# A change to a kernel

A Trainium2 kernel in raw Bass. Each change is traced through the code before it is run; then its result is given, and at the end why.

## The inputs

From the reference program:

~~~python
D_MODEL = 1024
BATCH = 1
SEQ = 512
DEPTH = 2
N_MIX_HEADS = 16
HEAD_DIM = D_MODEL // N_MIX_HEADS
N_HEADS_DIL = 6
DILATED_PAIRS = ((128, 1), (512, 4), (2048, 16))
N_HEADS_DIFF = 4
DIFF_QK_DIM = HEAD_DIM // 2
N_HEADS_SB = 6
D_MIX = (N_HEADS_DIL + N_HEADS_DIFF + N_HEADS_SB) * HEAD_DIM
IN_SIZES = (N_HEADS_DIL * HEAD_DIM,) * 3 + (N_HEADS_DIFF * 2 * DIFF_QK_DIM,) * 2 + (N_HEADS_DIFF * HEAD_DIM,) + (N_HEADS_SB * HEAD_DIM,) * 3
D_IN = sum(IN_SIZES)
D_FF = 2816
Q_BLOCK = 128
NORM_EPS = 1e-6
N_NORMS = 6
D_MIX_2 = D_MODEL
HG_WIDTH = D_MIX_2 // 2
HG_HEAD_DIM = 128
HG_HEADS = HG_WIDTH // HG_HEAD_DIM
HG_CHUNK = 64
NSA_WIDTH = D_MIX_2 - HG_WIDTH
NSA_HEAD_DIM = 64
NSA_HEADS = NSA_WIDTH // NSA_HEAD_DIM
NSA_KV_GROUPS = 2
NSA_HPG = NSA_HEADS // NSA_KV_GROUPS
CMP_BLOCK = 32
CMP_STRIDE = 16
CMP_HIDDEN = 128
SLC_BLOCK = 64
SLC_TOPK = 16
SLC_LOCAL = 2
WINDOW = 512
Q_BLOCK_2 = 64
N_BUCKETS = 32
MAX_DISTANCE = 128
ALPHA = (2.0 * DEPTH) ** 0.25
def setup_inputs(seed=0):
    out = dict(first_inputs(seed))
    for name, value in second_inputs(seed + 1).items():
        if name != "x":
            out[name + "_2"] = value
    return out
def setup_inputs(seed=0):
    import zlib
    import numpy as np
    out = dict(_drawn_inputs(seed))
    spreads = {}
    factors = {'diff_subln_gain': 3.321,
     'hg_lb_param_2': 4.544,
     'hg_norm_w_2': 8.0,
     'cmp_pos_k_2': 64.0,
     'cmp_pos_v_2': 47.011,
     'rel_bias_2': 8.0}
    for name, (base, spread) in spreads.items():
        noise = np.random.default_rng([zlib.crc32(name.encode()), seed]).standard_normal(out[name].shape)
        drawn = base * np.exp(spread * noise) if base else spread * noise
        out[name] = __import__('jax').numpy.asarray(drawn.astype(out[name].dtype))
    for name, factor in factors.items():
        out[name] = (out[name] * factor).astype(out[name].dtype)
    return out
~~~

## The kernel

This version passes the check below. Parts that the changes do not touch are left out, as marked.

~~~python
from contextlib import ExitStack
import math
import numpy as np
import concourse.bass as bass
from concourse import mybir
F32 = mybir.dt.float32
F32R = mybir.dt.float32r
BF16 = mybir.dt.bfloat16
ALU = mybir.AluOpType
ACT = mybir.ActivationFunctionType
AX_X = mybir.AxisListType.X
P = 128
S = 512
NT = S // P
D = 1024
KD = D // P
FF = 2816
KF = FF // P
DEPTH = 2
NSLOT = 2
WIDE = KD * P
# ... lines 22 to 27 left out
ALPHA = (2.0 * DEPTH) ** 0.25
DIL, DIFF, SB = 6, 4, 6
DH = 64
# ... lines 31 to 33 left out
HG = 4
NSA = 8
# ... lines 36 to 42 left out
        self.tensor, self.width, self.at = tensor, width, 0
# ... lines 44 to 50 left out
def build(nc, t):
    ctx = ExitStack()
    with ctx:
        bank = [ctx.enter_context(nc.psum_tensor(f"bank{i}", [P, 512], F32)) for i in range(8)]
        base = -(-nc.sbuf_base // 64) * 64
        def at(name, floats, shape, dt=F32):
            n = int(np.prod(shape[1:])) * (2 if dt == BF16 else 4)
            assert base + 4 * floats + n <= nc.sbuf_usable_end, name
            return nc.alloc_sbuf_tensor_at(name, shape, dt, offset=base + 4 * floats)
        xT = at("xT", 0, [P, KD, S])
        yT = at("yT", 4096, [P, KD, S])
        hH = at("hH", 8192, [P, KD, S], F32R)
        hL = at("hL", 12288, [P, KD, S], F32R)
# ... lines 64 to 66 left out
        work = at("work", 22528, [P, 3072])
        small = at("small", 25600, [P, 512])
        mats = at("mats", 26112, [P, 7, P])
        matsb = at("matsb", 27008, [P, 2, P], BF16)
        M = 27136
# ... lines 72 to 77 stand in the diff
        aheadL = at("aheadL", M + 2 * KF * S, [P, WIDE], F32R)
        aheadH = at("aheadH", M + 2 * KF * S + WIDE, [P, WIDE], F32R)
        MW = ((nc.sbuf_usable_end - base) // 4 - M - S) // 16 * 16
        spH = at("spH", M + 16 * S, [P, 2, 1280], F32R)
        spL = at("spL", M + 16 * S + 2560, [P, 2, 1280], F32R)
        negR = at("negR", M + MW - 2 * P, [P, 2, P], F32R)
        acc = at("acc", M + MW, [P, S])[:, :]
# ... lines 85 to 87 left out
        def sem(name):
            nsem[name] = ctx.enter_context(nc.semaphore(name))
            return nsem[name]
# ... lines 91 to 93 left out
        slots_done = sem("slots_done")
        xsq_ready = sem("xsq_ready")
        xsq_summed = sem("xsq_summed")
        acc_steps = sem("acc_steps")
# ... lines 98 to 102 left out
        tab_in = sem("tab_in")
# ... lines 104 to 118 left out
        bias_out = ctx.enter_context(nc.semaphore("bias_out"))
# ... lines 120 to 131 left out
        o_taken = sem("o_taken")
# ... lines 133 to 143 left out
        d_rs = sem("d_rs")
        d_out = sem("d_out")
# ... lines 146 to 157 stand in the diff
        var_ready = sem("var_ready")
        sub_ready = sem("sub_ready")
# ... lines 160 to 169 left out
        c_back = sem("c_back")
# ... lines 171 to 178 left out
        dec_exp = sem("dec_exp")
# ... lines 180 to 182 left out
        a_mask = sem("a_mask")
        a_sum = sem("a_sum")
        u_ready = sem("u_ready")
        st_ready = sem("st_ready")
        ho_ready = sem("ho_ready")
        hsq = sem("hsq")
        hsum = sem("hsum")
        hrs = sem("hrs")
        hout = sem("hout")
        hmix = sem("hmix")
# ... lines 193 to 195 left out
        sq = sc.take(2 * S).rearrange("p (b s) -> p b s", b=2)
        lnv = sc.take(S)
        rs = sc.take(S)
        tmp = sc.take(2 * S).rearrange("p (b s) -> p b s", b=2)
# ... lines 200 to 203 left out
        onesD, blk64, negL, ident, negones = (mats[:, i, :] for i in (MEAN, HEAD_MEAN, NEG_FROM, IDENT, NEG1))
        def slot_sem(eng, n, i=0, per=0):
            eng.wait_ge(slot_in[n % NSLOT], i * (16 * per // NSLOT) + 16 * (n // NSLOT + 1))
        def landed(eng, n, i=0, per=0):
# ... lines 208 to 210 left out
        def parts_of(n, per=0):
# ... lines 212 to 216 left out
        def product(eng, out, n, c0, c1, hi, lo, first, last, per=0):
# ... lines 218 to 221 left out
        def load(eng, n, src, width, i=0, per=0):
# ... lines 223 to 241 left out
        def hi(eng, n, width=WIDE, i=0, per=0):
            if n >= total_slots[0]:
                return
            slot_sem(eng, n, i, per)
            if per or (n >= NSLOT and n not in spares and n not in ahead):
                eng.wait_ge(slots_done, i * per + (n - NSLOT + 1))
            eng.activation(parts_of(n, per)[0][:, 0:width], ring[:, n % NSLOT, 0:width], ACT.Copy).then_inc(w_hi, 1)
        def lo(eng, n, width=WIDE, i=0, per=0):
# ... lines 250 to 264 left out
        def add_squares(eng, r, m, i=0, per=0):
# ... lines 266 to 284 left out
        def pe_stat_in(eng, p, columns=False):
# ... lines 286 to 291 left out
        def act_root(eng, q, eps, on=6):
# ... lines 293 to 299 left out
        def act_split(eng, xr, gains, squares, third=None):
# ... lines 301 to 334 left out
        def dve_post(eng, q, n, g, third, h0=None, gains=None, b=None):
# ... lines 336 to 345 left out
        def pair_of(eng, n, h0, banks=(0, 2)):
# ... lines 347 to 359 left out
        def pe_ffn(eng, c, n0, h0, free, stat=None, norm=None):
# ... lines 361 to 413 left out
        def ln_free(q):
            def wait(eng, m, i=0, per=0):
                eng.wait_ge(y_done, i * per + (8 * q + m + 1))
            return wait
        def act_y(eng, r, n1, per_tile, m, i=0, per=0):
# ... lines 419 to 421 left out
        def dve_y(eng, r, m, i=0, per=0):
# ... lines 423 to 431 left out
        def act_silu(eng, c, n0, stat=None, third=False):
# ... lines 433 to 465 left out
        def act_down(eng, n1, take, within=None):
# ... lines 467 to 485 left out
        def act_ffn(eng, c, r, n0, q, third=False):
# ... lines 487 to 520 left out
        def pe_proj_T(eng, n0, a, z, banks, h0=None, stat=None):
# ... lines 522 to 565 left out
        def pe_proj_N(eng, n0, banks, w=512, per=(2, 2, 2, 2), taken=None):
# ... lines 567 to 582 left out
        def dve_proj_N(eng, n0, banks, dst, w=512, slots=4, scale=None):
# ... lines 584 to 594 left out
        PR = 12
# ... lines 596 to 613 left out
        for u, (pair, i) in enumerate(units):
# ... lines 615 to 661 left out
            def mean_square(n):
                if n:
                    eng.wait_ge(p_max, len(maps))
                    eng.wait_ge(p_back, 2 * len(units))
                    z_pair(eng, 0, (0,))
                eng.wait_ge(d_sq, n + 1)
                eng.wait_ge(*((p_max, len(maps)) if n == 0 else (tp_free, 16)))
                eng.matmul(bank[3 + 3 * n][:, :], blk64, dsq, start=True, stop=True).then_inc(d_sum, 1)
# ... lines 670 to 791 left out
        def z_pair(eng, pair, parts=(0, 1, 3, 2)):
# ... lines 793 to 807 left out
        def pe_stick(eng):
            def cum(h):
                for n, b in enumerate(Z_ORDER):
                    eng.wait_ge(z_parts, 8 * h + 2 * n + 2)
                    for a in range(b + 1):
                        c0, c1 = zcols(a, b * P, S)
# ... lines 814 to 842 left out
        def dve_stick(eng):
# ... lines 844 to 847 left out
            def softplus(h, a):
                c0, c1 = zcols(a, a * P, S)
# ... lines 850 to 868 left out
        def act_stick(eng):
            def first(h):
# ... lines 871 to 873 left out
                for a in range(NT):
                    c0, c1 = zcols(a, a * P, S)
# ... lines 876 to 883 left out
            def weights(h):
# ... lines 885 to 887 left out
                for a in range(NT):
                    c0, c1 = zcols(a, a * P, S)
# ... lines 890 to 908 left out
        def tile_end(n0, per, m, before):
            last = m * per + per - 1
            if last % 8 == 7:
                return slots_done, n0 + last // 8 + 1
            return tile_done, before + sum((t * per + per - 1) % 8 != 7 for t in range(m + 1))
        def pe_tile(eng, out, n0, per, m, made, parts_h, parts_l, qs=None):
            for q in range(per) if qs is None else qs:
                slot, pos = divmod(m * per + q, 8)
                if pos == 0:
                    landed(eng, n0 + slot)
                if m < 2 and made[q]:
                    eng.wait_ge(*made[q])
                mm = product(eng, out, n0 + slot, pos * P, (pos + 1) * P, parts_h[q], parts_l[q],
                             q == 0, q == per - 1)
                if pos == 7:
                    mm.then_inc(slots_done, 1)
                elif q == per - 1:
                    mm.then_inc(tile_done, 1)
# ... lines 927 to 929 left out
        def pe_early1(eng, m, qs=None):
# ... lines 931 to 938 left out
        def pe_out1(eng):
            n1 = n_out + A1
# ... lines 941 to 944 left out
        def act_out1(eng):
            for m in range(KD):
                eng.wait_ge(y_done, 8 + m + 3)
                eng.wait_ge(sq_used, 8 + m + 1)
                eng.activation(sq[:, m % 2, :], yT[:, m, :], ACT.Square).then_inc(sq_ready, 1)
                if m in (1, 4, 6):
                    hi(eng, n_out + A1 + 2 + (1, 4, 6).index(m))
        def dve_out1(eng):
            eng.wait_ge(early_out, KD)
            for m in range(KD):
                eng.wait_ge(*tile_end(n_out + A1, B1, m, KD - 1))
                eng.tensor_tensor(yT[:, m, :], bank[4 + m % 2][:, :], early[:, m, :], ALU.add).then_inc(y_done, 1)
# ... lines 957 to 971 stand in the diff
                                 parts_h[kc], parts_l[kc], kc == 0, kc == KD - 1)
                mm.then_inc(slots_done, 1)
            for m in range(KD):
                col(m)
        found = {"slot_in0": 32, "slot_in1": 32, "w_hi": 3, "w_lo": 3, "slots_done": 2, "h_hi": KD, "h_ready": KD,
                 "xsq_ready": KD, "g_free": 2, "sq_used": 2, "y_done": 2}
        def start_layer(block):
            names = sorted(nsem, key=lambda name: nsem[name].num)
            cuts = [0] + [names.index([n for n in names if n in found][k]) for k in (3, 6, 9)] + [len(names)]
            def clear(eng, quarter):
                mine = names[cuts[quarter]:cuts[quarter + 1]]
                first = 0
                for k in range(1, len(mine) + 1):
                    if k == len(mine) or nsem[mine[k]].num != nsem[mine[k - 1]].num + 1:
                        eng.sem_clear(range(nsem[mine[first]].num, nsem[mine[k - 1]].num + 1))
                        first = k
# ... lines 988 to 1067 left out
        FFN_SLOTS = 2 * KF + 3 * KD
        A, B = 2 * KF, 3 * KD
# ... lines 1070 to 1180 left out
        HQ, HGT, NQ, KCM, VCM, KSL, KWI = 0, 4, 8, 12, 13, 14, 15
# ... lines 1182 to 1187 left out
        tab2 = mix[:, forget_at:forget_at + NSA * S].rearrange("p (h s) -> p h s", h=NSA)
# ... lines 1189 to 1193 left out
        gwcol = par[:, 192:193]
        g1, b1, g2, b2 = (small[:, 8 * n:8 * n + 8] for n in range(4))
# ... lines 1196 to 1207 left out
        sc.at = both_at
# ... lines 1209 to 1334 left out
        def act_turn(eng, j):
            eng.wait_ge(slots_done, n_in2 + T2_SLOT[j] + 1)
            p = T2_ORDER[j]
            eng.activation(projT[:, p, :], bank[turn_bank(j)][:, :], ACT.Copy,
                           scale=-DH ** -0.5 if NQ <= p < NQ + 4 else 1.0).then_inc(tp_free, 1)
        def pe_turn(eng, j, kcs=range(KD)):
# ... lines 1341 to 1364 left out
        def act_hgrn_turn(eng):
            for h in range(HG):
# ... lines 1367 to 1369 left out
                eng.activation(kT[:, h, :], bank[K_BANKS[h]][:, :], ACT.Copy).then_inc(k_back, 1)
# ... lines 1371 to 1374 left out
        def dve_hgrn_keys(eng):
            for b in range(3):
# ... lines 1377 to 1382 stand in the diff
            eng.wait_ge(vp_free, 8)
            def decays(u):
                h, b = divmod(u, NT)
                if u:
                    eng.wait_ge(dec_exp, 2 * u)
# ... lines 1388 to 1391 left out
            def scores(u):
# ... lines 1393 to 1395 left out
                if u:
                    eng.wait_ge(a_mask, 2 * u)
# ... lines 1398 to 1400 left out
                eng.matmul(bank[3][:, 3 * P:4 * P], kT[:, h, b * P:(b + 1) * P],
                           projT[:, HQ + h, b * P:(b + 1) * P], start=True, stop=True,
# ... lines 1403 to 1411 stand in the diff
                if b == NT - 1:
                    return
                if b == 0 and h >= 2:
                    eng.wait_ge(hrs, 2 * h - 3)
                n = 3 * h + b
                if n:
                    eng.wait_ge(st_ready, n)
# ... lines 1419 to 1435 left out
            for u in range(HU + 2):
                if u < HU:
# ... lines 1438 to 1440 left out
                    if u >= 7 and u % NT == NT - 1:
                        mean_square(u // NT - 1)
                    update(u)
                if 1 <= u <= HU:
# ... lines 1445 to 1451 stand in the diff
        def act_hgrn(eng):
            for u in range(HU + 4):
                if u < HU:
                    eng.wait_ge(dec_ready, u + 1)
                    if u >= 2:
                        eng.wait_ge(q_dec, 2 * u - 2)
                        eng.wait_ge(k_dec, u - 1)
                        eng.wait_ge(st_ready, (u - 1) // NT * 3 + min((u - 1) % NT, 3))
# ... lines 1460 to 1470 left out
                if (u >= 8 and u % NT == 0) or u == HU + NT - 1:
                    h = min(u // NT - 2, HG - 1) if u < HU + NT - 1 else HG - 1
                    eng.wait_ge(hsum, h + 1)
                    eng.activation(lnv, bank[7][:, :], ACT.Ln, bias=EPS_RMS, scale=D / P).then_inc(hrs, 1)
                    eng.wait_ge(hrs, 2 * h + 1)
# ... lines 1476 to 1481 stand in the diff
                h, b = divmod(u, NT)
                q = projT[:, HQ + h, b * P:(b + 1) * P]
                eng.wait_ge(dec_exp, 2 * u + 2)
                if u >= 2:
                    eng.wait_ge(a_ready, u - 1)
                if u >= 4:
                    eng.wait_ge(ho_ready, u - 3)
# ... lines 1489 to 1504 stand in the diff
                        queries(u + 1)
                    eng.wait_ge(a_ready, u + 1)
                    if u:
                        eng.wait_ge(a_sum, u)
                    for half in range(2):
                        eng.tensor_tensor(AM[:, half * 512:half * 512 + 512], bank[2 + half][:, :],
                                          lmask[:, half * 512:half * 512 + 512], ALU.mult).then_inc(a_mask, 1)
                    if b < NT - 1:
# ... lines 1513 to 1516 left out
                        if b == 0:
                            eng.tensor_copy(ST[:, n % 4, :], bank[7][:, 0:P]).then_inc(st_ready, 1)
                        else:
                            eng.wait_ge(st_ready, n)
                            eng.scalar_tensor_tensor(ST[:, n % 4, :], ST[:, (n - 1) % 4, :],
                                                     E[:, u % 2, 1023:1024], bank[7][:, 0:P],
                                                     ALU.mult, ALU.add).then_inc(st_ready, 1)
                    eng.wait_ge(a_mask, 2 * u + 2)
                    if u >= 2:
# ... lines 1526 to 1532 stand in the diff
                eng.wait_ge(dec_exp, 2 * u + 2)
                if u >= 2:
                    eng.wait_ge(a_ready, u - 1)
                eng.tensor_tensor(KL[:, u % 2, :, :], E[:, u % 2, 0:LEVELS * P].rearrange("p (l s) -> p l s", l=LEVELS),
                                  kT[:, h, b * P:(b + 1) * P].unsqueeze(1).broadcast_to([P, LEVELS, P]),
                                  ALU.mult).then_inc(k_dec, 1)
# ... lines 1539 to 1561 left out
        sc.at = both_at
# ... lines 1563 to 1565 left out
        probC = projT[:, KCM:KCM + 2, :]
        pslot_c = sc.take(4 * P).rearrange("p (r m n) -> p r m n", r=2, m=2)
# ... lines 1568 to 1570 left out
        NU = 4 * NT
        CMP, SLC, WIN = range(3)
# ... lines 1573 to 1578 left out
        def cmp_slot(u, g):
            hp, i = divmod(u, NT)
            at = 64 * (i % 2) + 32 * g
            return pslot_c[:, hp % 2, i // 2, at:at + cw(i)]
        def score_bank(w, g, m):
            if w == CMP:
# ... lines 1585 to 1592 stand in the diff
                for o, (w, g) in enumerate(MADE):
                    lo = g * DH
# ... lines 1595 to 1601 left out
            def turn(u, w):
                i = u % NT
                for g in range(2):
# ... lines 1605 to 1607 left out
                    for j in range(i + 1):
                        mm = eng.transpose(bank[5 + g][:, j * P:(j + 1) * P], pslot[u % 3][:, w - 1, g, j * P:(j + 1) * P],
                                           ident)
# ... lines 1611 to 1624 stand in the diff
                        for g in range(2):
                            lo = g * DH
# ... lines 1627 to 1629 left out
                for i in (0, 2, 1, 3):
                    if i == 1:
                        mm.then_inc(c_half, 1)
                        eng.wait_ge(c_half, hp + 1)
                    for g in range(2):
                        lo, row = g * DH, 64 * (i % 2) + 32 * g
                        mm = eng.matmul(o[lo:lo + DH, i * P:(i + 1) * P], vcmp[row:row + cw(i), 0:DH],
                                        probC[row:row + cw(i), hp % 2, i // 2 * P:(i // 2 + 1) * P], start=False,
# ... lines 1638 to 1654 stand in the diff
            eng.tensor_scalar(g2d, g2d, 1.0, None, ALU.add).then_inc(p_rec, 1)
            eng.wait_ge(p_rec, 1)
            eng.reciprocal(g2d, g2d).then_inc(p_rec, 1)
            eng.wait_ge(p_rec, 2)
# ... lines 1659 to 1665 stand in the diff
                hp, i = divmod(u, NT)
                n, r = (i + 1) * P, u % 3
# ... lines 1668 to 1670 left out
                eng.tensor_tensor(recip[r].rearrange("p (g w) -> p g w", g=2), recip[r].rearrange("p (g w) -> p g w", g=2),
                                  gate[:, i, :].rearrange("p (w g h) -> p g w h", w=3, g=2)[:, :, :, hp],
                                  ALU.mult).then_inc(p_rec, 1)
                eng.wait_ge(p_rec, 2 * u + 5)
                at = 64 * (i % 2)
                both = pslot_c[:, hp % 2, i // 2, at:at + 64].rearrange("p (g n) -> p g n", g=2)[:, :, 0:cw(i)]
                eng.tensor_tensor(both, both, recip[r].rearrange("p (g w) -> p g w", g=2)[:, :, 0:1]
                                  .broadcast_to([P, 2, cw(i)]), ALU.mult).then_inc(c_norm, 1)
                for w in (SLC, WIN):
                    for g in range(2):
                        mine = pslot[r][:, w - 1, g, 0:n]
                        eng.tensor_scalar(mine, mine, recip[r][:, 3 * g + w:3 * g + w + 1], None,
                                          ALU.mult).then_inc(p_norm, 1)
            def back_cmp(hp):
# ... lines 1685 to 1691 stand in the diff
            for u in range(NU + 2):
                if u < NU:
# ... lines 1694 to 1703 stand in the diff
                            if hp >= 2:
                                eng.wait_ge(c_turn, hp - 1)
                        elif u >= 3:
# ... lines 1707 to 1714 stand in the diff
                    take((u - 2) // NT - 1)
            take(NSA // 2 - 1)
        def act_nsa(eng):
            def back(u):
                hp, i = divmod(u, NT)
# ... lines 1720 to 1730 left out
            for u in range(NU + 2):
                if u < NU:
                    i, r = u % NT, u % 3
                    for o, (w, g) in enumerate(READ):
# ... lines 1735 to 1738 left out
                        eng.activation(p, p, ACT.Exp, scale=-1.0, bias=least[r][:, k:k + 1],
                                       accum_out=sums[r][:, k:k + 1]).then_inc(p_exp, 1)
                if u >= 5 and (u - 1) % NT == 0:
# ... lines 1742 to 1747 stand in the diff
                x, y = xT[:, m, :], yT[:, m, :]
# ... lines 1749 to 1775 stand in the diff
                eng.matmul(bank[7][:, :], onesD, sqsum, start=True, stop=False, skip_group_check=True)
            return shift, sums
        def pe_layer_norm(eng, q):
            eng.wait_ge(y_done, 8 * q + 8 + 2)
            eng.matmul(bank[6][:, :], onesD, yT[:, KD - 1, :], start=False, stop=True,
                       skip_group_check=True).then_inc(e_ready, 1)
# ... lines 1782 to 1798 stand in the diff
                eng.tensor_copy(sqsum, bank[SQ_BANK[0]][:, :]).then_inc(c_sum, 1)
# ... lines 1800 to 1826 stand in the diff
                eng.tensor_tensor(yT[:, m, :], yT[:, m, :], bank[6][:, :], ALU.subtract).then_inc(sub_ready, 1)
            def scale(m):
                eng.wait_ge(sub_ready, 8 * q + m + 1)
                eng.scalar_tensor_tensor(yT[:, m, :], yT[:, m, :], g[:, m:m + 1], rs,
                                         ALU.mult, ALU.mult).then_inc(t_ready, 1)
            def low(m):
                eng.wait_ge(h_hi, h0 + m + 1)
                eng.scalar_tensor_tensor(hL[:, m, :], yT[:, m, :], b[:, m:m + 1], hH[:, m, :],
                                         ALU.add, ALU.subtract).then_inc(h_ready, 1)
# ... lines 1836 to 1843 left out
            for m in range(KD):
                if m + 3 < KD:
                    sub(m + 3)
                if m + 1 < KD:
                    scale(m + 1)
# ... lines 1849 to 1855 stand in the diff
        def act_x_scaled(eng):
            eng.activation(yT[:, KD - 1, :], xT[:, KD - 1, :], ACT.Copy, scale=ALPHA).then_inc(x_scaled, 1)
        def act_ln(eng, q, b, third):
            eng.wait_ge(y_done, 8 * q + 8 + 2)
            eng.activation(sq[:, 0, :], yT[:, KD - 1, :], ACT.Square).then_inc(c_sq, 1)
# ... lines 1861 to 1875 left out
        n_out2 = 28
        n_ffn2 = n_out2 + KD
        n_next2 = n_ffn2 + FFN_SLOTS
# ... lines 1879 to 1884 left out
        with nc.Fori(0, DEPTH) as layer:
            with nc.Block() as block:
                @block.sync
                def _(sp):
# ... lines 1889 to 1898 left out
                    sp.dma_start(mix[:, span_at:span_at + 2048], t["table2"]).then_inc(span_in, 16)
                    stream(sp, layer, t["w8_2"], 8, 10, n_in2 + 8, WIDE)
# ... lines 1901 to 1909 stand in the diff
                    slot_sem(sp, n_next2 + 3)
                @block.tensor
                def _(pe):
# ... lines 1913 to 1923 left out
                    pe.wait_ge(k_back, HG)
# ... lines 1925 to 1927 left out
                    pe_proj_N(pe, n_vg, (6, 7, 0, 2), VG, VG_ROWS)
# ... lines 1929 to 1938 stand in the diff
                    pair_of(pe, n_next2, 16)
                @block.scalar
                def _(act):
# ... lines 1942 to 1962 left out
                    for h in range(HG):
                        act.activation(projT[:, HGT + h, :], projT[:, HGT + h, :], ACT.Silu).then_inc(silu_g, 1)
                    act.preload_act_table_set(EXP_LN)
                    act_hi(act, n_in2 + 16, 8)
                    act.wait_ge(vp_free, 12)
# ... lines 1968 to 1978 stand in the diff
                    act_down(act, n_ffn2 + A, lambda m, i, per: None, act_squares)
                    act_ln(act, 1, b2, n_next2 + 2)
                @block.vector
                def _(dve):
# ... lines 1983 to 1992 left out
                    dve_gates(dve)
# ... lines 1994 to 2013 stand in the diff
                    pool_hgrn(pool)
                    los(pool, n_out2 + 2, n_ffn2 + 2)
                    pool_ffn(pool, n_ffn2)
                    lo(pool, n_next2 + 2)
# ... lines 2018 to 2026 left out
def constants():
# ... lines 2028 to 2031 left out
    mult = np.where((dist >= 0) & (count > 0), count, 1)
# ... lines 2033 to 2045 left out
def columns(w):
    k, n = w.shape
    return w.reshape(k // P, P, n // P, P).transpose(2, 1, 0, 3).reshape(n // P, P, k)
# ... lines 2049 to 2060 left out
def split_out(w, k):
    c = columns(w).reshape(KD, P, KD, P).transpose(0, 2, 1, 3)
    return np.concatenate([v.reshape(-1, 8, P, P).transpose(0, 2, 1, 3).reshape(-1, P, WIDE)
                           for v in (c[:, :k], c[:, k:])])
# ... lines 2065 to 2122 left out
def laid_out_2(a, w_in_2, hg_lb_param_2, hg_norm_w_2, cmp_pos_k_2, cmp_w1_k_2, cmp_w2_k_2, cmp_pos_v_2,
# ... lines 2124 to 2132 left out
    order = [h * DH + g * 4 * DH + d for h in range(4) for g in range(2) for d in range(DH)]
    for l in range(DEPTH):
        c = np.cumsum([0, 512, 512, 512, 512, 512] + [128] * 6 + [24])
# ... lines 2136 to 2142 stand in the diff
        for kind, w in (("k", cmp_w1_k_2), ("v", cmp_w1_v_2)):
            w1[kind].append(w[l].reshape(16, 2, DH, P).transpose(1, 2, 0, 3).reshape(P, -1))
        pos = [np.concatenate([p[l].T] * 2, 0) for p in (cmp_pos_k_2, cmp_pos_v_2)]
        par.append(np.concatenate(pos + [cmp_w2_k_2[l], cmp_w2_v_2[l], hg_norm_w_2[l][:, None]], 1))
        ln.append(np.concatenate([by_partition(v[l]) for v in (ln1_g_2, ln1_b_2, ln2_g_2, ln2_b_2)], 1))
# ... lines 2148 to 2154 left out
def kernel(**inputs):
# ... lines 2156 to 2162 left out
    t["bias"] = nc.dram_tensor("bias", (P, NSA, S), F32).ap()
# ... lines 2164 to 2168 left out
~~~

## The check

Each version is built for the chip and then run in the instruction-level simulator with its race detector on. The run must end, and the outputs must be finite and agree with the reference within bounds. A version can fail by a data race, a semaphore race, a deadlock, NaN or inf, wrong values, a read of memory that it has not written, or a refusal by the build. The simulator fills memory that was never written with NaN and refuses most reads of bytes that still belong to an earlier tile.

## Change 1, to the kernel above

~~~diff
--- before.py
+++ after.py
@@ -72,6 +72,7 @@
         guH = at("guH", M, [P, KF, S], F32R)
         guL = at("guL", M + KF * S, [P, KF, S], F32R)
         early = at("early", 8192, [P, KD, S])
+        early_more = at("early_more", 12288, [P, 4, S])
         spareH = at("spareH", M + (2 * KF - 4) * S, [P, WIDE], F32R)
         spareL = at("spareL", M + (2 * KF - 2) * S, [P, WIDE], F32R)
         gfull = at("gfull", M + 2 * KF * S, [P, 2, S])
@@ -146,12 +147,16 @@
         y_done = sem("y_done")
         tile_done = sem("tile_done")
         early_out = sem("early_out")
+        tab_first = sem("tab_first")
+        tab_rest = sem("tab_rest")
         c_ready = sem("c_ready")
         x_scaled = sem("x_scaled")
+        mean_out = sem("mean_out")
+        mean_kept = sem("mean_kept")
+        early_mid = sem("early_mid")
         shift_ready = sem("shift_ready")
         c_sq = sem("c_sq")
         c_sum = sem("c_sum")
-        d_part = sem("d_part")
         e_ready = sem("e_ready")
         e_sq = sem("e_sq")
         v_ready = sem("v_ready")
@@ -957,15 +962,11 @@
                 if m:
                     add_squares(eng, 1, m - 1)
             add_squares(eng, 1, KD - 1)
-        def pe_out(eng, n0, free, made, parts_h, parts_l, norm=None):
+        def pe_out(eng, n0, free, made, parts_h, parts_l):
             def col(m):
                 free(eng, m)
                 landed(eng, n0 + m)
                 for kc in range(KD):
-                    if norm is not None and (m, kc) == (4, 4):
-                        pe_within(norm)[0](eng)
-                    if norm is not None and (m, kc) == (KD - 1, KD - 1):
-                        pe_within(norm)[1](eng)
                     if m == 0 and made[kc]:
                         eng.wait_ge(*made[kc])
                     mm = product(eng, bank[4 + m % 2][:, :], n0 + m, kc * P, (kc + 1) * P,
@@ -1377,6 +1378,7 @@
                 eng.wait_ge(suf_exp, b + 1)
                 eng.tensor_tensor(KDE[:, b, :], KDE[:, b, :], kN[:, b, :], ALU.mult).then_inc(kd_ready, 1)
         HU = HG * NT
+        A_MASKS = 2
         def pe_hgrn(eng):
             eng.wait_ge(suf_exp, 3)
             eng.wait_ge(kd_ready, 3)
@@ -1403,9 +1405,7 @@
                            skip_group_check=True).then_inc(a_ready, 1)
             def mean_square(h):
                 eng.wait_ge(hsq, h + 1)
-                eng.wait_ge(st_ready, min(3 * h + 6, 12))
-                if h == HG - 1:
-                    eng.wait_ge(hrs, 2 * h - 1)
+                eng.wait_ge(st_ready, 3 * h + 6)
                 eng.matmul(bank[7][:, :], onesD, sq[:, h % 2, :], start=True, stop=True).then_inc(hsum, 1)
             def update(u):
                 h, b = divmod(u, NT)
@@ -1445,7 +1445,11 @@
                     output(u - 1)
                 if u < 2 * LATE2:
                     pe_turn(eng, T2_EARLY + u // 2, range(4 * (u % 2), 4 * (u % 2) + 4))
-            mean_square(HG - 1)
+        def pe_hgrn_last(eng):
+            eng.wait_ge(hsq, HG)
+            eng.wait_ge(st_ready, 12)
+            eng.wait_ge(hrs, 2 * HG - 3)
+            eng.matmul(bank[7][:, :], onesD, sq[:, (HG - 1) % 2, :], start=True, stop=True).then_inc(hsum, 1)
         LATE2 = 16 - T2_EARLY
         def late2_done(u):
             return u // 2 - 1 if u % 2 == 0 and 1 <= u // 2 <= LATE2 else None
@@ -1476,6 +1480,12 @@
                     if h:
                         eng.wait_ge(hout, h)
                     eng.activation(rs, lnv, ACT.Exp, scale=-0.5).then_inc(hrs, 1)
+        def dve_head_out(eng, h):
+            eng.wait_ge(hrs, 2 * h + 2)
+            if h >= 2:
+                eng.wait_ge(hmix, 3 * (h - 2) + 1)
+            eng.scalar_tensor_tensor(tmp[:, h % 2, :], bank[4 + h % 2][:, :], gwcol, rs,
+                                     ALU.mult, ALU.mult).then_inc(hout, 1)
         def dve_hgrn(eng):
             eng.wait_ge(k_back, 4)
             def queries(u):
@@ -1489,16 +1499,10 @@
                 eng.tensor_tensor(QR[:, u % 2, :, :], E[:, u % 2, 0:LEVELS * P].rearrange("p (l s) -> p l s", l=LEVELS),
                                   q.unsqueeze(1).broadcast_to([P, LEVELS, P]), ALU.mult).then_inc(q_dec, 1)
                 eng.tensor_tensor(QI[:, u % 4, :], E[:, u % 2, LEVELS * P:8 * P], q, ALU.mult).then_inc(q_dec, 1)
-            def head_out(h):
-                eng.wait_ge(hrs, 2 * h + 2)
-                if h >= 2:
-                    eng.wait_ge(hmix, 3 * (h - 2) + 1)
-                eng.scalar_tensor_tensor(tmp[:, h % 2, :], bank[4 + h % 2][:, :], gwcol, rs,
-                                         ALU.mult, ALU.mult).then_inc(hout, 1)
             queries(0)
             for u in range(HU + 1):
                 if u >= 8 and u % NT == 0:
-                    head_out(u // NT - 2)
+                    dve_head_out(eng, u // NT - 2)
                 if u < HU:
                     h, b = divmod(u, NT)
                     if u + 1 < HU:
@@ -1526,7 +1530,6 @@
                         eng.wait_ge(ho_ready, u - 1)
                     eng.tensor_reduce(scs[:, u % 2, :], AM.rearrange("p (l s) -> p s l", l=8), AX_X,
                                       ALU.add).then_inc(a_sum, 1)
-            head_out(HG - 1)
         def pool_hgrn(eng):
             def keys(u):
                 h, b = divmod(u, NT)
@@ -1585,8 +1588,10 @@
                 return bank[4][:, 64 * g:64 * g + m]
             return bank[2 * (w - 1) + g][:, 0:m]
         def pe_nsa(eng):
-            eng.wait_ge(hout, 4)
             eng.wait_ge(tp_free, 16)
+            eng.wait_ge(dec_exp, 2 * HU)
+            eng.wait_ge(a_mask, A_MASKS * HU)
+            eng.wait_ge(hout, HG - 1)
             def scores(u):
                 hp, i = divmod(u, NT)
                 n = (i + 1) * P
@@ -1611,14 +1616,13 @@
                     mm.then_inc(p_turn, 1)
             def turn_cmp(hp):
                 eng.wait_ge(c_norm, 4 * hp + 4)
-                if hp:
-                    eng.wait_ge(o_taken, hp)
                 for m in range(2):
-                    mm = eng.transpose(bank[7][:, m * P:(m + 1) * P], pslot_c[:, hp % 2, m, :], ident)
+                    mm = eng.transpose(bank[4][:, (2 + m) * P:(3 + m) * P], pslot_c[:, hp % 2, m, :], ident)
                 mm.then_inc(c_turn, 1)
             def pv(hp):
                 eng.wait_ge(p_back, 16 * (hp + 1))
                 eng.wait_ge(c_back, hp + 1)
+                eng.wait_ge(early_out, EARLY_BEFORE[hp])
                 o = bank[7]
                 for w in range(2):
                     for j in range(NT):
@@ -1638,17 +1642,86 @@
                                         stop=(i == NT - 1), skip_group_check=True)
                 mm.then_inc(o_ready, 1)
             scores(0)
+            pe_hgrn_last(eng)
             scores(1)
+            pe_early2(eng, 0, (0, 1, 2))
+            eng.wait_ge(hout, HG)
             for u in range(NU):
                 if u + 2 < NU:
                     scores(u + 2)
+                if u % NT == NT - 1:
+                    turn_cmp(u // NT)
                 turn(u, SLC)
                 if u and u % NT == 0:
                     pv(u // NT - 1)
+                if u == 0:
+                    pe_early2(eng, 0, (3,))
+                if u == 2:
+                    eng.wait_ge(early_out, 1)
+                    eng.matmul(bank[7][:, :], onesD, early2(0), start=True, stop=True).then_inc(mean_out, 1)
+                if u in EARLY2_AT:
+                    pe_early2(eng, EARLY2_AT.index(u) + 1)
                 turn(u, WIN)
-                if u % NT == NT - 1:
-                    turn_cmp(u // NT)
             pv(NSA // 2 - 1)
+        EARLY2_AT = (3, 6, 7, 10, 11, 14, 15)
+        guess = sq[:, 1, :]
+        EARLY_BEFORE = [1 + sum(u < 4 * (hp + 1) for u in EARLY2_AT) for hp in range(NSA // 2)]
+        A2 = B2 = 4
+        A2_MADE = [(hmix, 3 * h + 3) for h in range(HG)]
+        B2_MADE = [(o_taken, 1 + hp) for hp in range(NSA // 2)]
+        def early2(m):
+            return early[:, m, :] if m < 4 else early_more[:, m - 4, :]
+        def pe_early2(eng, m, qs=None):
+            if m == 1:
+                eng.wait_ge(mean_kept, 1)
+            elif m:
+                eng.wait_ge(early_out, m)
+            elif qs[0] == 0:
+                eng.wait_ge(hrs, 2 * HG - 1)
+            for k, hp in enumerate(range(3)):
+                if m == 1 + sum(u < 4 * (hp + 1) for u in EARLY2_AT):
+                    eng.wait_ge(o_taken, hp + 1)
+            pe_tile(eng, bank[7][:, :], n_out2, A2, m, A2_MADE, [guH[:, HQ + h, :] for h in range(HG)],
+                    [guH[:, HGT + h, :] for h in range(HG)], qs)
+        def dve_early2(eng, m):
+            eng.wait_ge(*tile_end(n_out2, A2, m, 0))
+            eng.scalar_tensor_tensor(early2(m), xT[:, m, :], ALPHA, bank[7][:, :],
+                                     ALU.mult, ALU.add).then_inc(early_out, 1)
+            if m == 0:
+                return
+            if m == 1:
+                eng.wait_ge(mean_kept, 1)
+                eng.tensor_tensor(early2(0), early2(0), guess, ALU.subtract).then_inc(early_mid, 1)
+            eng.wait_ge(early_out, m + 1)
+            eng.tensor_tensor(early2(m), early2(m), guess, ALU.subtract).then_inc(early_mid, 1)
+            if m < KD - 1:
+                eng.wait_ge(early_mid, m + 1)
+                if m > 1:
+                    eng.wait_ge(acc_steps, m - 1)
+                eng.tensor_tensor(acc, early2(0) if m == 1 else acc, early2(m), ALU.add).then_inc(acc_steps, 1)
+        def act_guess(eng):
+            eng.wait_ge(mean_out, 1)
+            eng.activation(guess, bank[7][:, :], ACT.Copy, scale=float(KD)).then_inc(mean_kept, 1)
+        def pe_out2(eng):
+            n1 = n_out2 + A2
+            h, l = ([v[:, kc, :] for kc in range(HG, KD)] for v in (hH, hL))
+            first = (0, 1, 2)
+            for m, qs in ((0, first), (1, first), (0, (3,)), (1, (3,))) + tuple((m, None) for m in range(2, KD)):
+                if qs is None:
+                    eng.wait_ge(acc_steps, KD - 2 + m - 1)
+                if m == KD - 1:
+                    pe_tile(eng, bank[4 + m % 2][:, :], n1, B2, m, B2_MADE, h, l, (0, 1, 2))
+                    pe_within(0)[1](eng)
+                    qs = (3,)
+                pe_tile(eng, bank[4 + m % 2][:, :], n1, B2, m, B2_MADE, h, l, qs)
+        def dve_out2(eng, m):
+            if m == 0:
+                eng.wait_ge(early_mid, KD)
+            eng.wait_ge(*tile_end(n_out2 + A2, B2, m, KD // 2))
+            eng.tensor_tensor(yT[:, m, :], bank[4 + m % 2][:, :], early2(m), ALU.add).then_inc(y_done, 1)
+            if m < KD - 1:
+                eng.wait_ge(acc_steps, KD - 2 + m)
+                eng.tensor_tensor(acc, bank[4 + m % 2][:, :], acc, ALU.add).then_inc(acc_steps, 1)
         def dve_gates(eng):
             eng.wait_ge(gate_ready, 1)
             g2d = gate.rearrange("p b n -> p (b n)")
@@ -1659,7 +1732,8 @@
             eng.tensor_scalar(gate[:, 0, 0:8], gate[:, 0, 0:8], valid, None, ALU.mult).then_inc(p_rec, 1)
             eng.wait_ge(p_rec, 3)
         def dve_nsa(eng):
-            eng.wait_ge(tab_in, 16)
+            eng.wait_ge(tab_first, 16)
+            eng.wait_ge(ho_ready, HU)
             eng.memset(pslot_c[:, :, :, :], 0.0).then_inc(c_zero, 1)
             eng.wait_ge(c_zero, 1)
             def post(u):
@@ -1685,7 +1759,7 @@
                 eng.wait_ge(c_turn, hp + 1)
                 if hp >= 2:
                     eng.wait_ge(o_ready, hp - 1)
-                eng.tensor_copy(probC[:, hp % 2, 0:2 * P], bank[7][:, 0:2 * P]).then_inc(c_back, 1)
+                eng.tensor_copy(probC[:, hp % 2, 0:2 * P], bank[4][:, 2 * P:4 * P]).then_inc(c_back, 1)
             def take(hp):
                 eng.wait_ge(o_hi, hp + 1)
                 eng.tensor_tensor(hL[:, HG + hp, :], bank[7][:, :], hH[:, HG + hp, :], ALU.subtract).then_inc(o_taken, 1)
@@ -1694,10 +1768,14 @@
                     hp, i = divmod(u, NT)
                     n, r = (i + 1) * P, u % 3
                     c0 = S - P - i * P + CMP_END
+                    if u >= 5 and i == 1:
+                        back_cmp(hp - 1)
+                    if u == NT:
+                        eng.wait_ge(tab_rest, 32)
                     for o, (w, g) in enumerate(READ):
-                        h = hp + 4 * g
+                        table = tab2[:, hp + 4 * g, :] if hp else early[:, 6 + g, :]
                         m = cw(i) if w == CMP else n
-                        bias = tab2[:, h, c0:c0 + 16 * (m - 1) + 1:16] if w == CMP else tab2[:, h, S - n:S]
+                        bias = table[:, c0:c0 + 16 * (m - 1) + 1:16] if w == CMP else table[:, S - n:S]
                         out = cmp_slot(u, g) if w == CMP else pslot[r][:, w - 1, g, 0:m]
                         eng.wait_ge(s_ready, 6 * u + WRITTEN[o])
                         if w == CMP:
@@ -1707,8 +1785,14 @@
                             eng.wait_ge(p_turn, 4 * (u - 3) + 2 * (w - 1) + g + 1)
                         eng.tensor_tensor_reduce(out, score_bank(w, g, m), bias, 1.0, 3.0e38,
                                                  ALU.add, ALU.min, least[r][:, 3 * g + w:3 * g + w + 1]).then_inc(p_max, 1)
-                if u >= 5 and (u - 1) % NT == 0:
-                    back_cmp((u - 1) // NT - 1)
+                if u == NU + 1:
+                    back_cmp(NSA // 2 - 1)
+                if u == 0:
+                    dve_head_out(eng, HG - 1)
+                if u == 2:
+                    dve_early2(eng, 0)
+                if u - 2 in EARLY2_AT:
+                    dve_early2(eng, EARLY2_AT.index(u - 2) + 1)
                 if 1 <= u <= NU:
                     post(u - 1)
                 if u >= 6 and (u - 2) % NT == 0:
@@ -1742,6 +1826,10 @@
                     take((u - 1) // NT - 1)
                 if 1 <= u <= NU:
                     back(u - 1)
+                if u == 3:
+                    act_guess(eng)
+                if u in (4, 9, 13):
+                    hi(eng, n_out2 + 2 + (4, 9, 13).index(u))
         def dve_sum(eng, q, n1, per_tile, m, i=0, per=0):
             eng.wait_ge(slots_done, i * (per * per_tile) + (n1 + per_tile * (m + 1)))
             if per == 0:
@@ -1749,27 +1837,28 @@
             else:
                 x, y = (v[:, bass.ds(i * per + m, 1), :].rearrange("p a s -> p (a s)") for v in (xT, yT))
             eng.scalar_tensor_tensor(y, x, ALPHA, bank[4 + m % 2][:, :], ALU.mult, ALU.add).then_inc(y_done, 1)
-        SHIFTED = (4, 6)
-        ADDED = (0, SHIFTED[0])
+        SHIFT = 6
+        OUT_SUMS = 2 * KD - 3
         SQ_BANK = (1, 3)
         sqsum = tmp[:, 1, :]
-        def add_output(eng, q, m, i=0, per=0):
-            eng.wait_ge(y_done, i * per + (8 * q + m + 3))
+        def add_output(eng, m, i=0, per=0):
+            eng.wait_ge(y_done, i * per + (8 + m + 3))
             if m == 0:
                 eng.tensor_copy(acc, yT[:, 0, :]).then_inc(acc_steps, 1)
                 return
             y = yT[:, m, :] if per == 0 else yT[:, bass.ds(i * per + m, 1), :].rearrange("p a s -> p (a s)")
-            eng.wait_ge(acc_steps, i * per + (ADDED[q] + m))
+            eng.wait_ge(acc_steps, i * per + (OUT_SUMS + m))
             eng.tensor_tensor(acc, acc, y, ALU.add).then_inc(acc_steps, 1)
         def pe_within(q):
             def shift(eng):
-                eng.wait_ge(acc_steps, ADDED[q] + SHIFTED[q])
+                eng.wait_ge(acc_steps, OUT_SUMS + SHIFT)
                 eng.matmul(bank[6][:, :], onesD, acc, start=True, stop=True,
                            skip_group_check=True).then_inc(shift_ready, 1)
             def sums(eng):
-                eng.wait_ge(c_ready, 8 * q + 8)
                 if q == 0:
-                    eng.wait_ge(d_part, 2)
+                    eng.wait_ge(acc_steps, OUT_SUMS)
+                else:
+                    eng.wait_ge(c_ready, 8)
                 eng.matmul(bank[6][:, :], onesD, acc if q == 0 else yT[:, KD - 2, :], start=True, stop=False,
                            skip_group_check=True)
                 eng.wait_ge(c_sum, 7 * q + 7)
@@ -1782,17 +1871,15 @@
             eng.wait_ge(c_sq, 8 * q + 8)
             eng.matmul(bank[7][:, :], onesD, sq[:, 0, :], start=False, stop=True,
                        skip_group_check=True).then_inc(v_ready, 1)
-        def center(eng, q, m):
-            eng.wait_ge(shift_ready, q + 1)
+        def center(eng, m):
+            eng.wait_ge(shift_ready, 1)
             if m == KD - 1:
-                eng.wait_ge(x_scaled, q + 1)
+                eng.wait_ge(x_scaled, 1)
             else:
-                eng.wait_ge(y_done, 8 * q + m + 3)
-            eng.scalar_tensor_tensor(yT[:, m, :], bank[6][:, :], -KD / SHIFTED[q], yT[:, m, :],
+                eng.wait_ge(y_done, 8 + m + 3)
+            eng.scalar_tensor_tensor(yT[:, m, :], bank[6][:, :], -KD / SHIFT, yT[:, m, :],
                                      ALU.mult, ALU.add).then_inc(c_ready, 1)
-        CENTERED = [(0, 1, 2, 3, 7, 4, 5, 6), (0, 1, 2, 3, 4, 5, 7, 6)]
-        def centered(q, m):
-            return 8 * q + CENTERED[q].index(m) + 1
+        CENTERED = (0, 1, 2, 3, 4, 5, 7, 6)
         def add_square(eng, q, m):
             eng.wait_ge(c_sq, 8 * q + m + 1)
             if m == 0:
@@ -1800,27 +1887,18 @@
                 return
             eng.wait_ge(c_sum, 7 * q + m)
             eng.tensor_tensor(sqsum, bank[SQ_BANK[m % 2]][:, :], sqsum, ALU.add).then_inc(c_sum, 1)
-        def dve_ln(eng, q, g, b, h0, n1, per_tile, third):
-            n = SHIFTED[q]
-            for m in CENTERED[q][:n + 1]:
-                center(eng, q, m)
-            for m in (0, 1) if q == 0 else range(n):
-                add_square(eng, q, m)
-            for m in range(n, KD - 1):
-                dve_sum(eng, q, n1, per_tile, m)
-                center(eng, q, m)
-                if q == 0 and m == n + 1:
-                    eng.wait_ge(c_ready, centered(q, m))
-                    eng.tensor_tensor(acc, yT[:, n, :], yT[:, m, :], ALU.add).then_inc(d_part, 1)
-                if q == 0 and m == n + 2:
-                    eng.wait_ge(c_ready, centered(q, m))
-                    eng.wait_ge(d_part, 1)
-                    eng.tensor_tensor(acc, acc, yT[:, m, :], ALU.add).then_inc(d_part, 1)
-                for k in ((2,), (3, 4), (5, 6))[m - n] if q == 0 else (KD - 2,):
-                    add_square(eng, q, k)
-            eng.wait_ge(slots_done, n1 + per_tile * KD)
-            eng.wait_ge(c_ready, 8 * q + 8)
+        def dve_shifted(eng, n1):
+            for m in CENTERED[:SHIFT + 1]:
+                center(eng, m)
+            for m in range(SHIFT):
+                add_square(eng, 1, m)
+            dve_sum(eng, 1, n1, 3, SHIFT)
+            center(eng, SHIFT)
+            add_square(eng, 1, SHIFT)
+            eng.wait_ge(slots_done, n1 + 3 * KD)
+            eng.wait_ge(c_ready, 8)
             eng.tensor_tensor(yT[:, KD - 1, :], bank[5][:, :], yT[:, KD - 1, :], ALU.add).then_inc(y_done, 1)
+        def dve_ln(eng, q, g, b, h0, third):
             def sub(m):
                 if m == KD - 1:
                     eng.wait_ge(y_done, 8 * q + 8 + 2)
@@ -1849,7 +1927,10 @@
                 low(m)
             third_lo(eng, third)
         def act_square(eng, q, m):
-            eng.wait_ge(c_ready, centered(q, m))
+            if q == 0:
+                eng.wait_ge(y_done, m + 3)
+            else:
+                eng.wait_ge(c_ready, CENTERED.index(m) + 1)
             if m >= 2:
                 eng.wait_ge(c_sum, 7 * q + m - 1)
             eng.activation(bank[SQ_BANK[m % 2]][:, :], yT[:, m, :], ACT.Square).then_inc(c_sq, 1)
@@ -1901,9 +1982,12 @@
                     for k, c in enumerate(VG_ROWS):
                         load(sp, n_vg + k, t["vg_2"][bass.ds(layer, 1), k, :, 0:c * VG].rearrange("a p n -> (a p) n"), c * VG)
                     stream(sp, layer, t["w8_2"], 18, 8, n_in2 + 22, WIDE)
+                    sp.wait_ge(slots_done, n_out2)
+                    sp.wait_ge(bias_out, 16)
+                    sp.dma_start(early[:, 6:8, :], t["bias"][:, 0:NSA:4, :]).then_inc(tab_first, 16)
                     sp.wait_ge(ho_ready, HU)
-                    sp.wait_ge(bias_out, 16)
-                    sp.dma_start(tab2, t["bias"]).then_inc(tab_in, 16)
+                    for h in (1, 5):
+                        sp.dma_start(tab2[:, h:h + 3, :], t["bias"][:, h:h + 3, :]).then_inc(tab_rest, 16)
                     stream(sp, layer, t["w8_2"], 26, KD - 2 + A, n_out2 + 2, WIDE)
                     stream_down(sp, layer, t["down_2"], 0, n_ffn2 + A)
                     stream(sp, layer, t["next_2"], 0, 4, n_next2, WIDE)
@@ -1929,10 +2013,7 @@
                     pe.wait_ge(vp_free, 12)
                     pe_hgrn(pe)
                     pe_nsa(pe)
-                    pe_out(pe, n_out2, ln_free(0), [(hmix, 12), None, None, None]
-                           + [(o_taken, 1 + pair) for pair in range(4)],
-                           [guH[:, HQ + h, :] for h in range(HG)] + [hH[:, kc, :] for kc in range(HG, KD)],
-                           [guH[:, HGT + h, :] for h in range(HG)] + [hL[:, kc, :] for kc in range(HG, KD)], norm=0)
+                    pe_out2(pe)
                     pe_layer_norm(pe, 0)
                     pe_ffn(pe, 0, n_ffn2, 8, ln_free(1), norm=1)
                     pe_layer_norm(pe, 1)
@@ -1968,11 +2049,13 @@
                     act.activation(gate, vg[:, :, 256:280], ACT.Exp, scale=-1.0).then_inc(gate_ready, 1)
                     act_hgrn(act)
                     act_nsa(act)
-                    act_x_scaled(act)
-                    for m in range(KD):
-                        hi(act, n_out2 + m + 2)
-                        for k in ((), (), (), (0, 1, 2, 3), (4,), (5,), (6,), ())[m]:
-                            act_square(act, 0, k)
+                    hi(act, n_out2 + 5)
+                    for m in range(KD - 1):
+                        act_square(act, 0, m)
+                        if m % 2:
+                            hi(act, n_out2 + 6 + m // 2)
+                        if m == KD - 3:
+                            hi(act, n_ffn2 + 1)
                     act_ln(act, 0, b1, n_ffn2 + 2)
                     act_silu(act, 0, n_ffn2, third=True)
                     act_x_scaled(act)
@@ -1994,20 +2077,22 @@
                     dve.wait_ge(span_in, 16)
                     dve_hgrn(dve)
                     dve_nsa(dve)
-                    for m in range(SHIFTED[0]):
-                        dve_sum(dve, 0, n_out2, 1, m)
-                        add_output(dve, 0, m)
-                    dve_ln(dve, 0, g1, b1, 8, n_out2, 1, n_ffn2 + 2)
+                    for m in range(KD):
+                        dve_out2(dve, m)
+                        if m:
+                            add_square(dve, 0, m - 1)
+                    dve_ln(dve, 0, g1, b1, 8, n_ffn2 + 2)
                     dve_ffn(dve, 0, n_ffn2, False)
                     dve_sum(dve, 1, n_ffn2 + A, 3, 0)
-                    add_output(dve, 1, 0)
+                    add_output(dve, 0)
                     with dve.Fori(0, 2) as i:
                         for m in (1, 2):
                             dve_sum(dve, 1, n_ffn2 + A, 3, m, i, 2)
-                            add_output(dve, 1, m, i, 2)
-                    dve_sum(dve, 1, n_ffn2 + A, 3, SHIFTED[1] - 1)
-                    add_output(dve, 1, SHIFTED[1] - 1)
-                    dve_ln(dve, 1, g2, b2, 16, n_ffn2 + A, 3, n_next2 + 2)
+                            add_output(dve, m, i, 2)
+                    dve_sum(dve, 1, n_ffn2 + A, 3, SHIFT - 1)
+                    add_output(dve, SHIFT - 1)
+                    dve_shifted(dve, n_ffn2 + A)
+                    dve_ln(dve, 1, g2, b2, 16, n_next2 + 2)
                 @block.gpsimd
                 def _(pool):
                     los(pool, 3, n_in2 + 24)
@@ -2136,7 +2221,7 @@
         hq, hf, hi, hg, nq, kc, vc, ks, vs, kw, vw, gt = (w_in_2[l][:, c[i]:c[i + 1]] for i in range(12))
         w8 += [columns(np.concatenate([kc, vc, hq[:, :P]], 1)), rows(hf, 512, 2),
                columns(np.concatenate([hq[:, P:], hg], 1)), rows(hi, 512, 2),
-               columns(np.concatenate([ks, kw, nq[:, order]], 1)), columns(np.concatenate([w_out_2[l][:512], w_out_2[l][512:][order]])),
+               columns(np.concatenate([ks, kw, nq[:, order]], 1)), split_out(np.concatenate([w_out_2[l][:512], w_out_2[l][512:][order]]), 4),
                gate_up(w_ffn_gate_2[l], w_ffn_up_2[l])]
         vg.append(parts(np.concatenate([vs, vw, gt], 1).reshape(KD, P, VG), VG_ROWS, VG))
         w11.append(down(w_ffn_down_2[l]))
~~~

### Trace

1. Hunks in the diff's order.
- `early_more` at 12288 floats, [P, 4, S]: aliases `hL[:, 0:4]`.
- New semaphores `tab_first`, `tab_rest`, `mean_out`, `mean_kept`, `early_mid`; `d_part` goes.
- `pe_out` loses its `norm` calls.
- `A_MASKS`; the last `mean_square` moves to `pe_hgrn_last` (bank 7, `hsq`, `st_ready`, `hrs`, `hsum`).
- `dve_head_out` becomes its own function; head 3's call moves into `dve_nsa`.
- `pe_nsa` opens on `dec_exp`, `a_mask` and `hout` 3; `turn_cmp` moves from bank 7 to bank 4, columns 256:512, and `pv` waits on `early_out`.
- `pe_early2`, `dve_early2`, `act_guess`, `pe_out2`, `dve_out2` are new (banks 4, 5, 7; `acc`, `guess`, `early_out`, `early_mid`, `acc_steps`, `tile_done`).
- The bias tables split: heads 0 and 4 in `early[:, 6:8]`, the rest in `tab2`.
- `back_cmp` moves before the score reads; ACT gets `act_guess` and earlier `hi` calls.
- `SHIFT`, `OUT_SUMS`, `centered`, `dve_ln` and `dve_shifted` rework the layer norm; the sequences of the engine blocks and `split_out` for the weight follow.

2. Bias tables. Is every head loaded before its read? `t["bias"][:, 0:NSA:4, :]` fills two slots with heads 0 and 4; `hp == 0` reads `early[:, 6 + g, :]`. The other DMAs load heads 1..3 and 5..7, and `hp + 4 * g` with hp 1..3 names exactly those. `tab_first` reaches 16 from one DMA; `tab_rest` reaches 32 only when both have landed, and the wait stands at u = 4, before the first `tab2` read. The Trainium skill says that only the full DMA increment means all data landed; both waits ask for the full sum. The `early` DMA follows `slots_done >= n_out2`, so the products that read `hH` are over.

3. Last head. Can bank 5 be overwritten before head 3 is read? Head 3 lies in bank 4 + 3 % 2 = 5. Scores use banks 0..4 and `hout` 3 frees bank 4 (head 2). PE waits `hout` 4 before the first `turn`, which writes banks 5 and 6. `dve_head_out(3)` at DVE u = 0 needs `hrs` 8; ACT gets `hsum` 4 from `pe_hgrn_last`, placed after `scores(0)`. No cycle there: `scores(1)` needs only DVE's u = 0 reads.

4. Bank 4 is now shared between the compressed scores and `turn_cmp`. Could DVE read while PE transposes? At PE u = 3, `turn_cmp(0)` waits `c_norm` 4, which `post(3)` gives at DVE u = 4 after the reads of u = 4. DVE's next bank 4 read is at u = 5, and `back_cmp(0)` precedes it with a wait on `c_turn` 1. At the end, `turn_cmp(3)` follows `post(15)`, and `back_cmp(3)` runs at u = 17. The collision stays excluded.

5. Bank 7 in the early tiles.
- First: `pe_early2(0, (0, 1, 2))` waits `hrs` 7, which is after the Ln read; q = 3 follows at u = 0 with `hmix` 12. `tile_done` becomes 1, DVE u = 2 makes `early_out` 1, the mean matmul runs, and ACT u = 3 gives `mean_kept` 1.
- m = 1 at PE u = 3 ends slot 28; DVE u = 5 makes `early_out` 2, and `pv(0)` at PE u = 4 waits `EARLY_BEFORE[0]` = 2. DVE u = 5 needs only `scores(5)`, issued at PE u = 3, so it arrives.
- Middle: m = 4 at u = 10 waits `early_out` 4 and `o_taken` 2; `take(1)` is at DVE u = 10 and does not need PE past u = 8.
- Last: m = 7 at u = 15 waits `early_out` 7, from DVE u = 16; DVE u = 17 gives 8 for `pv(3)`.

6. Hi copies: 30, 31, 32 at u = 4, 9, 13; then 33; then 34, 35, 36 after m = 1, 3, 5; then 37. That is the old set 30..37. `hi(30)` needs `slots_done` 29, given by m = 1 at PE u = 3.

7. `acc_steps` counts: `dve_early2` m = 1..6 gives 6; `dve_out2` m = 0..6 gives 7 more; 13 = `OUT_SUMS`. `pe_out2` m = 2 waits 7, when bank 4 has been read twice; m = 7 waits 12. For the first tiles, slot 32 takes positions 0..2, 4..6, 3, 7, so its `slots_done` increment is still last. `tile_done` after the early half is 4 = `KD // 2`. These counts agree.

8. End of `pe_out2`. At m = 7 PE issues q = 0, 1, 2 and then `pe_within(0)[1](eng)`, and only after it sets `qs = (3,)` and issues the last product. `sums` waits `acc_steps` 13, then `eng.wait_ge(c_sum, 7 * q + 7)`, which is 7 for q = 0. Who brings `c_sum` to 7? `add_square` increments once per call, m = 0 by the `tensor_copy`, m = 1..6 by the add. The seventh increment is `add_square(dve, 0, 6)`.

9. The DVE block's order is `dve_out2(dve, m)`, then `if m: add_square(dve, 0, m - 1)`. At m = 6 it runs `dve_out2(6)`, then `add_square(5)`, leaving `c_sum` at 6 and `acc_steps` at 13. At m = 7, `dve_out2(7)` stands before `add_square(6)`. Its wait is `tile_end(32, 4, 7, 4)`: last = 7 * 4 + 3 = 31, 31 % 8 = 7, so `(slots_done, 32 + 3 + 1)` = 36.

10. Can `slots_done` reach 36 otherwise? That increment is on `pos == 7` of slot 35, which is m = 7, q = 3. PE issues it after `sums`, so PE stands at `c_sum >= 7` while DVE stands at `slots_done >= 36`. Could `c_sum` start higher? `found` does not list it, and q = 1 expects 7 more on top of 7, so each norm supplies exactly seven. The removed code's `dve_ln` called `add_square` on 5 and 6 before its final wait on all `slots_done`; the new sequence puts the seventh square behind that wait. ACT does give the square: `act_square(0, 6)` needs `y_done` 9, which `dve_out2(6)` provides, and `c_sum` 5. The blockage is therefore only the DVE order, on every schedule.

11. Weighing. The tables, bank 4, bank 7 and the counters close by printed waits. The cycle of steps 8 to 10 closes in layer 0: PE waits for `c_sum` 7, which lies behind a DVE wait for a product that PE has not issued. It does not depend on timing. The forecast is a hang at the end of the second mixer's output projection.

Verdict before the run: it deadlocks (chance of passing: 4 in 100).

### Result

The version deadlocked.

~~~text
DeadlockException: Deadlock detected!
simulate(): machine quiescent with 36 timeline(s) still parked — deadlock:
  core 0 I-10067: parked on SemWait { wait: SyncWait { sync_type: semaphore, id: 104, ant_name: Some("slots_done"), wait_mode: sem_ge_imm, wait_value: Some(36), wait_reg: None }, receive_overhead_ns: 7 }
  core 0 I-10483: parked on SemWait { wait: SyncWait { sync_type: semaphore, id: 103, ant_name: Some("w_lo"), wait_mode: sem_ge_imm, wait_value: Some(39), wait_reg: None }, receive_overhead_ns: 8 }
  core 0 I-10735: parked on SemWait { wait: SyncWait { sync_type: semaphore, id: 103, ant_name: Some("w_lo"), wait_mode: sem_ge_reg, wait_value: None, wait_reg: Some("SP_tmp_5523") }, receive_overhead_ns: 0 }
  core 0 I-7571: parked on SemWait { wait: SyncWait { sync_type: semaphore, id: 171, ant_name: Some("c_sum"), wait_mode: sem_ge_imm, wait_value: Some(7), wait_reg: None }, receive_overhead_ns: 29 }
[cut]
~~~

## Trying a fix

Steps 8 to 10 found this fault. The message shows both sides: `c_sum` 7 is PE's wait in `sums`, and `slots_done` 36 is the wait of `dve_out2(7)`. The repair has to run `add_square(dve, 0, 6)` before that wait and leave the other squares alone.

~~~diff
--- before.py
+++ after.py
@@ -2079,6 +2079,8 @@
                     dve_nsa(dve)
                     for m in range(KD):
+                        if m == KD - 1:
+                            add_square(dve, 0, m - 1)
                         dve_out2(dve, m)
-                        if m:
+                        if 0 < m < KD - 1:
                             add_square(dve, 0, m - 1)
                     dve_ln(dve, 0, g1, b1, 8, n_ffn2 + 2)
~~~

The seventh square needs `c_sq` 7, which ACT gives after `y_done` 9 and `c_sum` 5, both present after m = 6. PE can then issue the last product. The count stays seven. One risk is ACT's `hi(n_ffn2 + 1)` before `act_square(0, 6)`: were slot 37 not exempt from its ring wait, it would need `slots_done` 36. The printed waits for `w_lo` 39 suggest slot 37 was already split, so this weighs little. Chance of passing: 82 in 100.

The patched version passed the check.

The pass confirms that the order in step 9 closed the cycle and that no second fault stops the run; the patched version was not run on a chip. It cures the fault and keeps the whole change, giving up only that the last add of `dve_out2` could precede the seventh square. Moving `pe_within(0)[1](eng)` behind the last product would also break the cycle, but would give up its place inside the tile. "the printed waits for `w_lo` 39" is too many: one wait carries 39, the other takes its value from a register. The reading of slot 37 guessed at left-out lines; the pass bears out that its hi copy does not wait for the last product.

## Why change 1 failed

The rule comes from the code: each engine works through its own program, and a wait is met only by increments already made or ones that can still be issued. Before the change the vector block ran the squares of 5 and 6 ahead of its last wait on the products, so the tensor engine's wait inside the last tile could be met. A chip would hang too: the Trainium skill's debugging page lists unsatisfiable semaphore waits as a cause of hangs, and no increment is left to come.

The trace in hindsight. The forecast was right, and steps 8 to 10 decided it. Steps 5 and 10 leave out waits. Step 5's "DVE u = 5 needs only `scores(5)`" is too narrow: `back_cmp(0)` there also waits for `c_turn` 1, and `dve_early2` with m = 1 for `slots_done` 29 and `mean_kept` 1; PE issues what these need by u = 3, so the conclusion holds. Step 10 lists `y_done` 9 and `c_sum` 5 for `act_square(0, 6)` but not the `hi` of slot 37 that stands before it, so "only the DVE order" was not settled by the printed lines; the patched version's pass settles it. Recounts hold: seven squares per norm, `acc_steps` 6 + 7 = 13, `tile_done` 4, `hi` 30 to 37, `EARLY_BEFORE` first 2 and last 8.

Step 4's "The collision stays excluded" rests partly on left-out lines: `scores(6)` at PE u = 4 may write bank 4, and its waits are not printed beside `back_cmp(0)`. Step 3's account of `scores(1)` rests on unprinted waits too. The patched version keeps both arrangements, so the checker raised nothing there; the deadlock alone does not settle them.

To carry over. When a wait stands in the middle of an accumulation and the order of any engine that helps to meet it changes, list every increment it needs and check that no engine giving one is first held, directly or through another engine, on a product issued after that wait.
